# A change to a kernel

A Trainium2 kernel in raw Bass. Each change is traced through the code before it is run; then its result is given, and at the end why.

## The inputs

From the reference program:

~~~python
D_MODEL = 1024
BATCH = 1
SEQ = 512
DEPTH = 2
DEC_BATCH = 8
DEC_SEQ = 1
PAST_LEN = 2048
PAGE_SIZE = 128
N_A_LAYERS = DEPTH // 2
N_B_LAYERS = DEPTH - N_A_LAYERS
D_FF = 2816
HG_HEADS = 8
HG_DK = D_MODEL // HG_HEADS
HG_DV = D_MODEL // HG_HEADS
HG_CHUNK = 64
MLA_HEADS = 8
QK_NOPE = 128
QK_ROPE = 64
V_HEAD = 128
KV_RANK = 256
Q_RANK = 384
ROPE_THETA = 10000.0
Q_BLOCK = 128
EPS = 1e-6
SM_SCALE = (QK_NOPE + QK_ROPE) ** -0.5
kernel_name = 'hgrn2_mla_yoco_macaron_step'
_drawn_inputs = setup_inputs
def setup_inputs(seed: int = 0) -> dict:
    key = jax.random.key(seed)
    ks = iter(jax.random.split(key, 40))
    D = D_MODEL
    n_pages = PAST_LEN // PAGE_SIZE
    n_pool = (DEC_BATCH * n_pages * 5) // 4
    def nrm(shape, scale):
        return scale * jax.random.normal(next(ks), shape, jnp.float32)
    def gain(shape):
        return 1.0 + nrm(shape, 0.02)
    page_table = jax.random.permutation(next(ks), n_pool)[: DEC_BATCH * n_pages]
    page_table = page_table.reshape(DEC_BATCH, n_pages).astype(jnp.int32)
    return {
        'x_prompt': nrm((BATCH, SEQ, D), 1.0),
        'x_sample': nrm((DEC_BATCH, DEC_SEQ, D), 1.0),
        'c_prompt': nrm((BATCH, D), 1.0),
        'c_sample': nrm((DEC_BATCH, D), 1.0),
        'state_hgrn': nrm((N_A_LAYERS, DEC_BATCH, HG_HEADS, HG_DK, HG_DV), 0.5),
        'cache_ckv': nrm((n_pool, PAGE_SIZE, KV_RANK), 1.0),
        'cache_krope': nrm((n_pool, PAGE_SIZE, QK_ROPE), 1.0),
        'page_table': page_table,
        'w_ada': nrm((DEPTH, D, 9 * D), 0.5 * D ** -0.5),
        'b_ada': nrm((DEPTH, 9 * D), 0.02),
        'g_norm': gain((DEPTH, 3, D)),
        'w_ffn_gu': nrm((DEPTH, 2, D, 2 * D_FF), D ** -0.5),
        'w_ffn_down': nrm((DEPTH, 2, D_FF, D), D_FF ** -0.5),
        'hg_w_in': nrm((N_A_LAYERS, D, 4 * D), D ** -0.5),
        'hg_lb': nrm((N_A_LAYERS + 1, D), 0.5),
        'hg_g_out': gain((N_A_LAYERS, D)),
        'hg_w_out': nrm((N_A_LAYERS, D, D), D ** -0.5),
        'kv_w_ada': nrm((D, 2 * D), 0.5 * D ** -0.5),
        'kv_b_ada': nrm((2 * D,), 0.02),
        'kv_g_norm': gain((D,)),
        'kv_w_down': nrm((D, KV_RANK + QK_ROPE), D ** -0.5),
        'kv_g_latent': gain((KV_RANK,)),
        'kv_w_uk': nrm((KV_RANK, MLA_HEADS, QK_NOPE), KV_RANK ** -0.5),
        'kv_w_uv': nrm((KV_RANK, MLA_HEADS, V_HEAD), KV_RANK ** -0.5),
        'q_w_down': nrm((N_B_LAYERS, D, Q_RANK), D ** -0.5),
        'q_g_norm': gain((N_B_LAYERS, Q_RANK)),
        'q_w_up': nrm((N_B_LAYERS, Q_RANK, MLA_HEADS, QK_NOPE + QK_ROPE), Q_RANK ** -0.5),
        'attn_w_out': nrm((N_B_LAYERS, MLA_HEADS * V_HEAD, D), (MLA_HEADS * V_HEAD) ** -0.5),
        'g_final': gain((D,)),
    }
def setup_inputs(seed=0):
    import zlib
    import numpy as np
    out = dict(_drawn_inputs(seed))
    spreads = {}
    factors = {'cache_ckv': 5.157,
     'cache_krope': 8.0,
     'g_norm': 3.114,
     'hg_g_out': 8.0,
     'kv_g_norm': 8.438,
     'kv_g_latent': 8.012,
     'q_g_norm': 8.0,
     'g_final': 2.732,
     'kv_b_ada': 2.759}
    for name, (base, spread) in spreads.items():
        noise = np.random.default_rng([zlib.crc32(name.encode()), seed]).standard_normal(out[name].shape)
        drawn = base * np.exp(spread * noise) if base else spread * noise
        out[name] = __import__('jax').numpy.asarray(drawn.astype(out[name].dtype))
    for name, factor in factors.items():
        out[name] = (out[name] * factor).astype(out[name].dtype)
    return out
~~~

## The kernel

This version passes the check below. Parts that the changes do not touch are left out, as marked.

~~~python
from contextlib import ExitStack, contextmanager
import concourse.bass as bass
from concourse import mybir
F32 = mybir.dt.float32
F32R = mybir.dt.float32r
U32 = mybir.dt.uint32
I32 = mybir.dt.int32
ALU = mybir.AluOpType
ACT = mybir.ActivationFunctionType
AX_X = mybir.AxisListType.X
P = 128
D = 1024
# ... lines 13 to 24 left out
H = 8
# ... lines 26 to 45 left out
C_L0, C_KV, C_L1 = 0, 72, 88
NMOD = 160
V_NORM, V_FINAL, V_KVN, V_LAT, V_Q, V_HG, V_LB = 0, 48, 56, 64, 66, 69, 77
NVEC = 93
# ... lines 50 to 67 left out
class Tally:
    def __init__(self):
        self.n, self.per, self.i = {}, {}, None
    def add(self, key, by=1):
        self.n[key] = self.n.get(key, 0) + by
    def at(self, key, extra=0, times=1):
        v = self.n.get(key, 0) * times + extra
        if self.i is not None and self.per.get(key, 0):
            return self.i * (self.per[key] * times) + v
        return v
    def words(self, k):
        passes = range(self.count if self.i is not None else 1)
        assert len({STREAM[k + n * self.per.get("split", 0)] for n in passes}) == 1, k
        return STREAM[k]
    @contextmanager
    def loop(self, eng, count, per):
        before = dict(self.n)
        with eng.Fori(0, count) as i:
            self.i, self.per, self.count = i, per, count
            yield i
        self.i = None
        for k in list(self.n):
            step = self.n[k] - before.get(k, 0)
# ... lines 91 to 115 stand in the diff
            ("ada", 2, 0), ("ada", 3, 0), ("comb", 0, 0), ("finish", 3, 0)]
def build(nc, a, y_prompt, y_sample, st_prompt, st_sample, ckv_prompt, kr_prompt, ckv_sample, kr_sample):
    ctx = ExitStack()
    with ctx:
        at = [(nc.sbuf_base + 63) // 64 * 64]
        def place(name, shape, dt=F32, where=None):
            words = 1
# ... lines 123 to 150 left out
        vec = place("vec", [P, NVEC])
# ... lines 152 to 161 left out
        low = place("low", [P, 2, H])
# ... lines 163 to 173 left out
        sel = place("sel", [P, H])
# ... lines 175 to 182 left out
        ql = place("ql", [P, RK, NS, H])
        qrs = place("qrs", [ROPE, NS, H])
# ... lines 185 to 192 left out
        end = nc.sbuf_usable_end
# ... lines 194 to 205 left out
        (og, gg, qs, fg, kk, vv), e3 = group(
            ar, ("og", [P, H, NT], F32), ("gg", [P, H, NT], F32), ("qs", [P, 2, NT], F32), ("fg", [P, 2, NT], F32),
            ("kk", [P, 2, NT], F32), ("vv", [P, 2, NT], F32))
        (sgs, s1), e19 = group(scr, ("sgs", [P, 2, NT], F32), ("s1", [P, NT], F32))
        sgx, s2 = sgs[:, 0, :], sgs[:, 1, :]
# ... lines 211 to 213 left out
        (o_hi, o_lo), _ = group(ar, ("o_hi", [P, H, NT], F32R), ("o_lo", [P, H, NT], F32R))
# ... lines 215 to 230 left out
        (srow, pts, ctr, ol_hi, ol_lo, qpad), e11 = group(
            scr, ("srow", [P, 512], F32), ("pts", [P, 4, P], F32), ("ctr", [P, 4, 256], F32),
            ("ol_hi", [P, RK, NS, H], F32R), ("ol_lo", [P, RK, NS, H], F32R), ("qpad", [P, 2, 4, GW], F32))
# ... lines 234 to 236 left out
        (smx, snb, ssum, qdup, dup, snew), e16 = group(
            small, ("smx", [P, NS], F32), ("snb", [P, NS], F32), ("ssum", [P, NS], F32), ("qdup", [P, NS, H], F32),
            ("dup", [ROPE, P], F32), ("snew", [GW, NS], F32))
        (tm, tnew, dm, em, den, rden, wn, wnz, wts, selw), e17 = group(
            ar, ("tm", [NS, GW], F32), ("tnew", [NS, GW], F32), ("dm", [NS, CG + 1, GW], F32),
            ("em", [NS, CG + 1, GW], F32), ("den", [NS, CG, GW], F32), ("rden", [NS, GW], F32), ("wn", [NS, GW], F32),
            ("wnz", [NS, NS, H], F32), ("wts", [P, NS], F32), ("selw", [P, NS, H], F32))
# ... lines 244 to 249 left out
        assert max(e0, e1, e3, e7, e8, e10, e12, e18) <= end, (ar, end, e0, e1, e3, e7, e8, e10, e12, e18)
# ... lines 251 to 278 left out
        chain = sem("vector_step")
# ... lines 280 to 291 left out
        head_sq = sem("head_squared")
        head_root = sem("head_root_taken")
        head_root_s = sem("head_sample_root_taken")
        head_hi = sem("head_normed")
# ... lines 296 to 401 left out
        def _(sp):
# ... lines 403 to 423 left out
            def ada(view, col, s):
                columns(view, col, D, ADA_K * s, ADA_K)
# ... lines 426 to 511 left out
        def _(pool):
# ... lines 513 to 522 left out
            pool.dma_start(vrow[V_Q:V_HG, :], rows_of(a["q_g_norm"][0])).then_inc(s_in, 16)
            pool.dma_start(vrow[V_HG:V_LB, :], rows_of(a["hg_g_out"][0])).then_inc(s_in, 16)
# ... lines 525 to 534 left out
            def head_out(h, q):
                pool.wait_ge(st_done, T.at("head", 1))
                pool.nop(nofuse=True)
                pool.dma_start(st_p_v[bass.ds(h, 1)].rearrange("a k v -> (a k) v"), st[:, 3, :]).then_inc(st_out, 16)
                pool.wait_ge(ss_done, T.at("head", 3, 2))
# ... lines 540 to 542 left out
                pool.wait_ge(st_out, T.at("head", 16, 16))
                pool.sem_inc(st_free, 1)
                pool.wait_ge(ss_out[q], T.at(f"head{q}", 16, 16))
                pool.wait_ge(outs_read, T.at("head", 1))
# ... lines 547 to 578 left out
            pool.wait_ge(o_read, H)
            for b in range(1, NS):
                pages(b)
            pool.wait_ge(st_out, 16 * H)
# ... lines 583 to 587 left out
        def _(pe):
# ... lines 589 to 612 left out
            def ada(slab):
                k0 = T.n.get("slot", 0)
                turns = LAND * (k0 // RAW + 1)
                if T.i is not None:
                    turns = T.i * (LAND * T.per["slot"] // RAW) + turns
                pe.wait_ge(landed[k0 % RAW], turns)
                if slab == 0 and (T.n.get("ada", 0) or T.i is not None):
                    pe.wait_ge(rows_copied, T.at("ada"))
                w = raw[k0 % RAW][:].rearrange("p (k n) -> p k n", k=ADA_K)
                for kk in range(ADA_K):
                    k = ADA_K * slab + kk
                    for g in range(CG):
                        mm = pe.matmul(ps[g * GW:(g + 1) * GW, 6, 0:ADA_W], scz[:, k, :],
                                       w[:, kk, g * ADA_W:(g + 1) * ADA_W], start=(k == 0), stop=(k == KD - 1),
                                       tile_position=(0, g * GW))
                mm.then_inc(slot_used, 1)
                T.add("slot")
                if slab == ADA_S - 1:
                    T.add("ada")
            def ada_comb():
                pe.wait_ge(rows_copied, T.at("ada"))
                if T.n.get("comb", 0) or T.i is not None:
                    pe.wait_ge(mods_added, T.at("comb"))
# ... lines 636 to 731 left out
            def ffn(l, j, xh, xl, hid, stats=True, beside=None):
                due = False
                for half, mn in ((0, MFA), (1, MFB)):
# ... lines 735 to 748 left out
                    for m in range(by_hand):
                        hidden(xh, xl, half == 0 and not rounds and m == 0, due and m == 0, not rounds and m == 0, stats)
                        due = due and m > 0
                    if left > by_hand:
                        with T.loop(pe, (left - by_hand) // 4, {"slot": 4, "lo": 4, "up": 4}):
# ... lines 754 to 768 left out
            def out_tile(c, k, k0):
# ... lines 770 to 775 left out
                mm = tile(c % 2, HIDDEN, hi[:, k - k0, col:col + P], lo[:, k - k0, col:col + P], o_hi[:, k, :], o_lo[:, k, :],
# ... lines 777 to 781 left out
            def second_out():
# ... lines 783 to 785 left out
                pe.wait_ge(head_hi, H)
# ... lines 787 to 792 left out
            def hgrn_step(events, q, first):
# ... lines 794 to 799 left out
                for kind, j, n in events:
# ... lines 801 to 833 left out
                    elif kind == "first_out":
                        for idx in range(j, j + n):
                            c, k = divmod(idx, 4)
                            if idx == 0:
                                pe.wait_ge(i_read, T.at("proj"))
                                pe.wait_ge(head_hi, 4)
# ... lines 840 to 844 left out
                    elif kind == "ada":
                        ada(j)
                    elif kind == "comb":
                        ada_comb()
                    elif kind == "stat":
                        pe.wait_ge(head_sq, T.at("ns", 1))
                        out, done = att()
                        pe.matmul(out, ones[:], s1[:, 0:NP], start=True, stop=True).then_inc(done, 1)
                        T.add("ns")
                    elif kind == "stats":
                        out, done = att()
                        pe.matmul(out[:, 0:NS], ones[:], s1[:, NP:NT], start=True, stop=True).then_inc(done, 1)
                    elif kind == "vt":
                        out, done = att()
                        pe.wait_ge(v_ready, T.at("head", 1))
                        pe.wait_ge(fk_done, T.at("head", 1))
                        pe.wait_ge(q_ready, T.at("head", 1))
# ... lines 862 to 864 left out
                    elif kind == "level":
                        if j:
                            pe.wait_ge(level_ready, T.at("level", j))
# ... lines 868 to 872 left out
                    elif kind == "outer":
# ... lines 874 to 878 left out
                    elif kind == "kt":
                        pe.wait_ge(level_ready, T.at("level", 8))
                        T.add("level", 8)
# ... lines 882 to 885 left out
                    elif kind == "state":
# ... lines 887 to 892 left out
                    elif kind == "out":
                        out, done = att()
                        for c in range(4):
                            s = slice(c * P, (c + 1) * P)
                            if c == 1:
                                pe.wait_ge(st_done, T.at("head", 1))
# ... lines 899 to 902 left out
                    elif kind == "outs":
                        out, done = att()
                        pe.wait_ge(ss_done, T.at("head", 3, 2))
# ... lines 906 to 908 left out
                        if j:
                            mm = pe.matmul(out[:, NS:2 * NS], ones[:], s1[:, NP:NT], start=True, stop=True)
                        mm.then_inc(done, 1)
                    elif kind == "end":
                        T.add("head")
# ... lines 914 to 928 left out
            for s in range(ADA_S):
                ada(s)
# ... lines 931 to 933 left out
            pe.transpose(ps[:, 5, 256:256 + NMOD - C_L1], brow1[:], ident[0:NMOD - C_L1, 0:NMOD - C_L1]
                         ).then_inc(start_t, 1)
            ada_comb()
            for s in range(ADA_S):
                ada(s)
            ada_comb()
# ... lines 940 to 949 stand in the diff
            second_out()
            ffn(0, 1, hn_hi, hn_lo, hidden_a)
            hi, lo = slabs(KD, 256)
            split()
            pe.wait_ge(x_upd, T.at("res", 1))
            z_end, slot_end = fresh_pair(hi, lo, hn_hi, hn_lo, True, (x_upd, T.at("res", 2)))
# ... lines 956 to 1122 left out
            pe.wait_ge(o_read, H)
            pe.wait_ge(qd_ready, 1)
            pe.matmul(ps[:, 3, 0:NS * H], dup[:], qrs[:].rearrange("p b h -> p (b h)"), start=True, stop=True
                      ).then_inc(qd_made, 1)
            def new_scores():
                for b in range(NS):
                    o = ps[0:H, 7, b:b + 1]
# ... lines 1130 to 1204 left out
            for r in range(RK):
# ... lines 1206 to 1208 left out
                for b in range(NS):
                    mm = pe.matmul(ps[:, 6, r * 64 + b * H:r * 64 + (b + 1) * H], ol_all[:, b, rp], selw[:, b, :],
# ... lines 1211 to 1215 left out
            for h in range(H):
# ... lines 1217 to 1249 left out
        def _(act):
            T = Tally()
            def split_hi():
# ... lines 1253 to 1256 left out
                if n:
                    r = k % RAW
                    turns = LAND * (k // RAW + 1)
                    if T.i is not None:
                        turns = T.i * (LAND * T.per["split"] // RAW) + turns
# ... lines 1262 to 1264 left out
            def ada(slab):
                split_hi()
                if slab == ADA_S - 1:
                    act.wait_ge(slot_used, T.at("slot", 1))
                    if T.n.get("ada", 0) or T.i is not None:
                        act.wait_ge(comb_done, T.at("ada"))
                    act.activation(rows[:], ps[:, 6, 0:ADA_W], ACT.Copy).then_inc(rows_copied, 1)
                    T.add("ada")
                T.add("slot")
# ... lines 1274 to 1280 left out
            def take_root(n, out, dst):
                act.wait_ge(stats_done, T.at("sq"))
                act.activation(two(dst), pair[out], ACT.Sqrt, scale=1.0 / (n * P), bias=eps[:, 0:1]).then_inc(root_done, 1)
# ... lines 1284 to 1291 left out
            def x_root_of():
                act.wait_ge(x_stats, T.at("xn", 1, 2))
                act.activation(root8[:], ps[:, 5, NP - HT:HT], ACT.Sqrt, scale=1.0 / D, bias=eps[:, 0:1]).then_inc(x_root_s, 1)
                act.wait_ge(x_stats, T.at("xn", 2, 2))
                act.activation(two(root[:]), pair[2], ACT.Sqrt, scale=1.0 / D, bias=eps[:, 0:1]).then_inc(x_root, 1)
                T.add("xn")
            def scaled(c, xh):
                if c == 0:
                    act.wait_ge(amod_done, T.at("norm", 1))
                    T.add("norm")
                act.activation(xh[:, c, 0:NP], x[:, c, 0:NP], ACT.Copy, scale=amod[:, c, 0:1]).then_inc(aff_done, 1)
# ... lines 1303 to 1311 left out
            def ffn(l, j, xh=None, stats=True, beside=None):
                for half, mn in ((0, MFA), (1, MFB)):
                    rounds = ADA_ROUNDS[l, j][half]
                    for n in range(rounds):
                        for m in range(ADA_S):
                            hidden(stats and half == 0 and n == 0 and m == 0)
                            ada(m)
                            if beside is not None and half == 0 and n == 0:
                                beside(m)
                    for m in range(mn - ADA_S * rounds):
                        hidden(stats and half == 0 and rounds == 0 and m == 0)
                    for c in range(KD):
                        split_hi()
                        T.add("slot")
                        if half and c % 2:
                            for n in (c - 1, c):
                                x_square(n, updated(n))
                                if xh is not None:
                                    scaled(n, xh)
                                else:
                                    act.activation(yt[:, n, :], x[:, n, :], ACT.Copy, scale=vec[:, V_FINAL + n:V_FINAL + n + 1]
                                                   ).then_inc(y_done, 1)
                    T.add("res", KD)
            def out_projection(xh):
                for c in range(0, KD, 2):
                    split_hi()
                    T.add("slot")
                    for n in (c, c + 1):
                        x_square(n, updated(n))
                        scaled(n, xh)
                T.add("res", KD)
            def second_out(xh):
                for c in range(KD):
# ... lines 1345 to 1348 left out
                    scaled(c, xh)
                T.add("res", KD)
            def hgrn_step(events, q, h):
# ... lines 1352 to 1356 left out
                for kind, j, n in events:
                    if kind in ("tiles", "fresh"):
                        if j in (0, LATE) or n == 16:
                            split_hi()
                        for c in range(4):
# ... lines 1362 to 1368 left out
                            elif c == 1:
                                act.wait_ge(f_read, T.at("proj", 1))
                                act.activation(s2, s1[:], ACT.Sigmoid, scale=-1.0, bias=bcol[:, 2:3])
                                act.activation(s1[:], s1[:], ACT.Sigmoid, bias=bcol[:, 1:2]).then_inc(f_sig, 1)
# ... lines 1373 to 1379 left out
                    elif kind == "finish" and j == 3:
# ... lines 1381 to 1384 left out
                        act.activation(sgx.unsqueeze(1), gg[:, bass.ds(hn, 1), :], ACT.Sigmoid, bias=bcol[:, 4:5]
# ... lines 1386 to 1388 left out
                        if j in (0, 24):
                            split_hi()
                        if j in (14, 28):
                            T.add("slot")
                        if j == 28:
                            T.add("res", KD)
                    elif kind == "ada":
                        ada(j)
                    elif kind == "square":
                        act.wait_ge(fk_done, T.at("proj", 0 if j else 1))
                        if j == 2:
                            act.wait_ge(head_hi, H - 1)
                            for b in range(2):
                                act.wait_ge(att_read[b], T.at(f"att{b}", 1))
                        act.nop(nofuse=True)
                        act.activation(s1[:].unsqueeze(1), og[:, bass.ds(h if j == 2 else h - 1, 1), :], ACT.Square
                                       ).then_inc(head_sq, 1)
                        T.add("ns")
                    elif kind == "stat":
                        src, done, count, read = att()
                        act.wait_ge(done, count)
                        act.activation(s2[:, 0:NP], src, ACT.Sqrt, scale=1.0 / P, bias=eps[:, 0:1]).then_inc(read, 1)
# ... lines 1411 to 1413 left out
                    elif kind == "stats":
                        src, done, count, read = att()
                        act.wait_ge(done, count)
                        act.activation(s2[:, NP:NT], src[:, 0:NS], ACT.Sqrt, scale=1.0 / P, bias=eps[:, 0:1]).then_inc(read, 1)
# ... lines 1418 to 1420 left out
                    elif kind == "vt":
# ... lines 1422 to 1424 left out
                    elif kind == "kt":
# ... lines 1426 to 1428 left out
                    elif kind == "outer":
                        src, done, count, read = att()
                        act.wait_ge(done, count)
                        act.wait_ge(ss_done, T.at("head", j + 1, 2))
                        for b in range(4):
                            t = NP + 4 * j + b
                            mm = act.activation(kvo[:, b, :], src[:, b * P:(b + 1) * P], ACT.Copy, scale=kk[:, q, t:t + 1])
                        mm.then_inc(read, 1)
                    elif kind == "out":
                        src, done, count, read = att()
                        act.wait_ge(done, count)
                        act.activation(og[:, bass.ds(h, 1), 0:NP], src.unsqueeze(1), ACT.Copy).then_inc(read, 1)
                    elif kind == "outs":
                        src, done, count, read = att()
                        act.wait_ge(done, count)
                        if j:
                            act.activation(s2[:, NP:NT], src[:, NS:2 * NS], ACT.Sqrt, scale=1.0 / P, bias=eps[:, 0:1]
                                           ).then_inc(head_root_s, 1)
                        act.activation(og[:, bass.ds(h, 1), NP:NT], src[:, 0:NS].unsqueeze(1), ACT.Copy).then_inc(read, 1)
# ... lines 1448 to 1450 left out
                    elif kind == "end":
                        T.add("head")
                    elif kind in ("level", "state"):
# ... lines 1454 to 1467 left out
            act.activation(vec[:], ps[:, 5, 0:NVEC], ACT.Copy).then_inc(start_c, 1)
# ... lines 1469 to 1471 left out
            act.activation(low[:, 1, :], low[:, 0, :], ACT.Sigmoid, scale=-1.0).then_inc(low_done, 1)
            act.wait_ge(low_done, 1)
            act.activation(low[:, 0, :], low[:, 0, :], ACT.Sigmoid).then_inc(low_done, 1)
            for s in range(ADA_S):
                ada(s)
            act.wait_ge(x_placed, KD + 1)
            for c in range(KD):
                scaled(c, hn_hi)
            for s in range(ADA_S):
                ada(s)
            for c in range(KD):
# ... lines 1483 to 1493 stand in the diff
            def biased(n, dst):
                act.wait_ge(z_read, n + 1)
                act.activation(dst, dst, ACT.Identity, bias=bcol[:, n % 3:n % 3 + 1]).then_inc(z_ready, 1)
            split_hi()
            x_root_of()
            split_hi()
            for c in range(4):
                scaled(c, hnb_hi)
            biased(0, z[:, 0, :])
            biased(1, z[:, 1, :])
            for c in range(4, KD):
                scaled(c, hnb_hi)
# ... lines 1506 to 1548 left out
            for hp in range(4):
# ... lines 1550 to 1570 left out
                for u in range(10):
# ... lines 1572 to 1575 left out
                    if u < 8:
# ... lines 1577 to 1582 left out
                        act.activation(pp[:, w % 3, 0:n], src[:, 0:n], ACT.Exp, bias=nb[:, w:w + 1], scale=SM_SCALE,
# ... lines 1584 to 1596 left out
            def weights(b):
                act.wait_ge(smax_done, b + 1)
                act.activation(srow[:], ps[:, 3, :], ACT.Exp, bias=snb[:, b:b + 1], scale=SM_SCALE,
# ... lines 1600 to 1615 left out
            act.activation(em[:], dm[:], ACT.Exp, scale=SM_SCALE).then_inc(rescaled, 1)
# ... lines 1617 to 1619 left out
            def copy_y(w):
# ... lines 1621 to 1624 left out
                act.activation(ynat[:, t, c] if t < 4 else yns[:, c], ps[0:n, 4 + w % 4, :], ACT.Copy,
                               scale=rtok[0:n, t, 0:1]).then_inc(y_copied[0], 1)
            act.wait_ge(y_sums, 1)
            act.activation(rtok[:, 0:4, :], ps[:, 0, 0:8].rearrange("p (t a) -> p t a", a=2), ACT.Sqrt, scale=1.0 / D,
                           bias=eps[:, 0:1])
            act.activation(rtok[0:NS, 4, :], ps[0:NS, 0, 8:10], ACT.Sqrt, scale=1.0 / D, bias=eps[0:NS, 0:1]
# ... lines 1631 to 1635 left out
        def _(dve):
            T = Tally()
            def link(ins):
                ins.then_inc(chain, 1)
                T.add("chain")
                dve.wait_ge(chain, T.at("chain"))
# ... lines 1642 to 1656 left out
            def add_mods(col):
                dve.wait_ge(comb_done, T.at("comb", 1))
                for b in range(2):
                    cols = mods[:, bass.ds(col, 8), :].rearrange("p (g b) s -> p g b s", b=2)
                    added = bias[:, bass.ds(col, 8)].rearrange("p (g b) -> p g b", b=2)
                    ins = dve.tensor_tensor(cols[:, :, b, :],
                                            ps[:, 7, b * P:(b + 1) * P].rearrange("p (g s) -> p g s", g=CG)[:, :, 0:SEQS],
                                            added[:, :, b].unsqueeze(2).broadcast_to([P, CG, SEQS]), ALU.add)
                ins.then_inc(mods_added, 1)
                T.add("comb")
# ... lines 1667 to 1669 left out
            def split_act(src, hi, lo, done=None):
                link(dve.tensor_copy(hi, src))
                ins = dve.tensor_tensor(lo, src, hi, ALU.subtract)
                if done is not None:
                    ins.then_inc(done, 1)
# ... lines 1675 to 1682 left out
            def make_gate(base, factor):
                dve.wait_ge(mods_added, T.at("comb"))
# ... lines 1685 to 1688 left out
            def factors(base, gain):
                dve.wait_ge(mods_added, T.at("comb"))
# ... lines 1691 to 1694 left out
                dve.wait_ge(amod_done, T.at("norm"))
            def shifts(base, xh, xl):
                dve.wait_ge(mods_added, T.at("comb"))
# ... lines 1698 to 1703 left out
            def scaled(c, xh, xl):
# ... lines 1705 to 1713 left out
            def norm(xh, xl):
                T.add("xn")
                dve.wait_ge(x_root_s, T.at("xn"))
                link(dve.reciprocal(rs8[:], root8[:]))
                samples(xh, xl)
                dve.wait_ge(x_root, T.at("xn"))
                dve.reciprocal(rstd[:, 0:NP], root[:, 0:NP])
                link(dve.memset(rstd[:, NP:NT], 1.0))
            def column(n, m):
                return dve.tensor_copy(bcol[:, n:n + 1], ps[:, 2 * m + 1, HT:HT + 1])
            def hidden(m, hid, col=None, fresh=None):
# ... lines 1725 to 1727 left out
                if fresh is not None:
                    norm(*fresh)
# ... lines 1730 to 1742 left out
                split_act(hf[:], hi, lo, hid_done)
                T.add("up")
                T.add("slot")
            def residual(c, m, done=None):
# ... lines 1747 to 1753 left out
                xc = x[:, bass.ds(c, 1), :]
                g0 = gate[:, bass.ds(c * SEQS, 1)]
                link(dve.tensor_tensor(t9[:, m, 0:NS], pair[m][:, 1, HT - NS:HT], gate[:, bass.ds(c * SEQS + 1, NS)],
                                       ALU.mult))
                for lo, hi, t in ((0, HT, 0), (HT, NP, 1)):
                    dve.scalar_tensor_tensor(xc[:, :, lo:hi], pair[m][:, t, 0:hi - lo].unsqueeze(1), g0,
                                             xc[:, :, lo:hi], ALU.mult, ALU.add)
                dve.tensor_tensor(xc[:, :, NP:NT], xc[:, :, NP:NT], t9[:, m, 0:NS].unsqueeze(1), ALU.add
                                  ).then_inc(x_upd, 1)
            def prepared(c, xh, xl):
                add_square(c)
                if xh is not None:
                    scaled(c, xh, xl)
            def down(squares, xh=None, xl=None):
# ... lines 1768 to 1779 left out
                if squares and xh is not None:
                    scaled(KD - 1, xh, xl)
# ... lines 1782 to 1815 left out
            def second_out(*following):
# ... lines 1817 to 1826 left out
                scaled(KD - 1, xh, xl)
            def out_projection(gate_base, *following):
# ... lines 1829 to 1840 left out
                scaled(KD - 1, xh, xl)
            def hgrn_step(events, q, h, hnext, ada_col=None):
# ... lines 1843 to 1847 left out
                for kind, j, n in events:
                    if kind in ("tiles", "fresh"):
# ... lines 1850 to 1853 left out
                        for c in range(4):
                            if not j < 8 * (c + 1) <= j + n:
                                continue
                            if c == 0:
                                if kind == "fresh":
                                    norm(hn_hi, hn_lo)
# ... lines 1860 to 1862 left out
                            elif c == 1:
# ... lines 1864 to 1866 left out
                                dve.tensor_tensor(two(s1[:]), pair[1], two(rstd[:]), ALU.mult).then_inc(f_read, 1)
# ... lines 1868 to 1872 left out
                            else:
                                dve.wait_ge(slot_used, T.at("slot", 1))
                                column(4, 1)
                                dve.tensor_tensor(gg[:, bass.ds(hnext, 1), :].rearrange("p a (h n) -> p (a h) n", h=2),
                                                  pair[1], two(rstd[:]), ALU.mult).then_inc(g_read, 1)
                                T.add("slot")
                    elif kind == "finish":
# ... lines 1880 to 1883 left out
                        elif j == 1:
                            dve.wait_ge(f_sig, T.at("proj", 1))
                            lb, ub = low[:, 0, bass.ds(hnext, 1)], low[:, 1, bass.ds(hnext, 1)]
                            dve.tensor_scalar(fg[:, 1 - q, :], s1[:], ub, lb, ALU.mult, ALU.add)
                            dve.tensor_scalar(kk[:, 1 - q, :], s2, ub, None, ALU.mult).then_inc(fk_done, 1)
                        else:
                            dve.wait_ge(act_part, T.at("proj", 2, 2))
                            g = gg[:, bass.ds(hnext, 1), :]
                            dve.scalar_tensor_tensor(g, g, bcol[:, 4:5], sgx.unsqueeze(1), ALU.add, ALU.mult
                                                     ).then_inc(g_ready, 1)
                            T.add("proj")
                    elif kind == "first_out":
                        if j == 0:
                            make_gate(C_L0 + 40, 1.0)
# ... lines 1898 to 1901 left out
                        for c in range(KD):
                            if j <= 4 * c + 3 < j + n:
                                out_chunk(c)
                    elif kind == "ada":
                        ada_slot()
                    elif kind in ("stat", "stats"):
                        att()
# ... lines 1909 to 1925 stand in the diff
                        src, done, count, read = att()
                        dve.wait_ge(done, count)
                        qh, kh, fh = qs[:, q, 0:NP], kk[:, q, 0:NP], fg[:, q, 0:NP]
                        if j == 0:
                            dve.tensor_tensor(qh, qh, fh, ALU.mult).then_inc(level_ready, 1)
                            dve.tensor_tensor(attn[:].rearrange("p (c t) -> p c t", c=4),
                                              src.rearrange("p (c t) -> p c t", c=4),
                                              ident.unsqueeze(1).broadcast_to([P, 4, P]), ALU.mult).then_inc(read, 1)
# ... lines 1934 to 1949 left out
                        dve.copy_predicated(later(attn[:], j).rearrange("p (c b) m -> p c b m", c=4),
                                            picked.unsqueeze(1).broadcast_to([P, 4, P // (2 * m), m]),
                                            later(src, j).rearrange("p (c b) m -> p c b m", c=4)).then_inc(read, 1)
                    elif kind == "state":
                        src, done, count, read = att()
                        dve.wait_ge(done, count)
                        dve.wait_ge(st_free, T.at("head", 1))
# ... lines 1957 to 1963 left out
                        dve.wait_ge(st_done, T.at("head", 1))
                        dve.sem_inc(read, 1)
                    elif kind == "outer":
# ... lines 1967 to 1969 left out
                        if j == 0:
                            dve.wait_ge(ss_in[q], T.at(f"head{q}", 16, 16))
# ... lines 1972 to 1976 left out
                    elif kind in ("vt", "kt", "out", "outs"):
                        att()
                    elif kind == "end":
                        T.add("head")
                        T.add(f"head{q}")
            def small_norm(chunks, n, gain, hi, lo):
# ... lines 1983 to 1985 left out
                for c in range(n):
                    link(dve.scalar_tensor_tensor(chunks[:, c, :], chunks[:, c, :], vec[:, gain + c:gain + c + 1],
                                                  tn[:, 1, :], ALU.mult, ALU.mult))
                    split_act(chunks[:, c, :], hi[:, c, :], lo[:, c, :])
# ... lines 1990 to 1999 left out
            dve.tensor_reduce(sel[:], ident.rearrange("p (g h) -> p h g", g=CG)[:, 0:H, :], AX_X, ALU.add)
# ... lines 2001 to 2006 left out
            dve.tensor_tensor(low[:, 0, :], vec[:, V_LB:V_LB + H], vec[:, V_LB + H:V_LB + 2 * H], ALU.subtract
# ... lines 2008 to 2011 left out
            add_mods(C_L0 + 8)
            factors(C_L0, V_NORM)
            for c in range(KD):
                scaled(c, hn_hi, hn_lo)
            for _ in range(ADA_S):
                ada_slot()
            add_mods(C_L0)
            shifts(C_L0, hn_hi, hn_lo)
            for c in range(KD - 1):
                add_square(c)
            ffn(0, 0, C_L0 + 16, hidden_a, (hn_hi, hn_lo), (C_L0 + 24, V_NORM + 8, hn_hi, hn_lo), C_L0 + 8 * ADA_FIRST)
            dve.wait_ge(s_pt, 16 * SUB)
            dve.wait_ge(lane_done, 1)
            link(dve.tensor_scalar(lane[:], lane[:], SUB - 1, None, ALU.bitwise_and))
            link(dve.tensor_scalar(pt_sb[:], pt_sb[:], float(SUB), None, ALU.mult))
# ... lines 2027 to 2038 stand in the diff
            def latent(n, dst, m):
                if m == 0 and n in (0, 3):
                    dve.wait_ge(z_done, 1 + 2 * (n // 3))
                else:
                    dve.wait_ge(slot_used, T.at("slot", 1))
                    T.add("slot")
# ... lines 2045 to 2049 left out
            norm(hn_hi, hn_lo)
            modulation(C_L1, V_NORM + 24, hnb_hi, hnb_lo)
            split_lo()
            for c in range(2):
                scaled(c, hnb_hi, hnb_lo)
            latent(0, z[:, 0, :], 0)
            for c in range(2, 4):
                scaled(c, hnb_hi, hnb_lo)
            latent(1, z[:, 1, :], 1)
            for c in range(4, KD):
                scaled(c, hnb_hi, hnb_lo)
# ... lines 2061 to 2063 left out
            def latents(m):
                if m == 0:
                    dve.wait_ge(st_out, 16 * H)
                    for j in range(2):
                        dve.wait_ge(ss_out[j], 16 * H // 2)
# ... lines 2069 to 2082 left out
            norm(hnb_hi, hnb_lo)
# ... lines 2084 to 2092 left out
            for c in range(QK):
                dve.scalar_tensor_tensor(qz[:, c, :], qz[:, c, :], vec[:, V_Q + c:V_Q + c + 1], tn[:, 1, :],
# ... lines 2095 to 2107 left out
            link(dve.tensor_copy(dup[:].rearrange("p (a n) -> p a n", a=2),
                                 ident[0:ROPE, 0:ROPE].unsqueeze(1).broadcast_to([ROPE, 2, ROPE])))
# ... lines 2110 to 2169 left out
            link(dve.tensor_copy(qdup[:].rearrange("p b h -> p (b h)"), ps[:, 3, 0:NS * H]))
            def sequence_queries(b):
# ... lines 2172 to 2174 left out
                dve.tensor_copy(qpad[:, q, 0:RK, 0:H], ql[:, :, b, :])
                for e in range(2):
                    rp = slice(e * ROPE, (e + 1) * ROPE)
                    ins = dve.tensor_copy(qpad[rp, q, RK + e, 0:H], qdup[rp, b, :])
# ... lines 2179 to 2196 left out
            for b in range(NS):
                maxima(b)
                if b == 0:
                    dve.wait_ge(new_mul, 1)
                    dve.tensor_copy(snew[0:H, :], ps[0:H, 7, 0:NS]).then_inc(sel_ready, 1)
# ... lines 2202 to 2209 left out
            fan = lambda v: v.unsqueeze(1).broadcast_to([NS, CG, GW])
# ... lines 2211 to 2222 left out
            link(dve.tensor_tensor(wnz[:], ident[0:NS, 0:NS].unsqueeze(2).broadcast_to([NS, NS, H]),
                                   wn[:, 0:H].unsqueeze(1).broadcast_to([NS, NS, H]), ALU.mult))
            dve.wait_ge(wts_t, 1)
            link(dve.tensor_copy(wts[:], ps[:, 2, 0:NS]))
            dve.tensor_tensor(selw[:], sel[:].unsqueeze(1).broadcast_to([P, NS, H]),
                              wts[:].unsqueeze(2).broadcast_to([P, NS, H]), ALU.mult).then_inc(selw_done, 1)
            dve.wait_ge(olt_done, 1)
            combined = ps[:, 6, 0:RK * NS * H]
            split_act(combined, ol_hi[:].rearrange("p r b h -> p (r b h)"), ol_lo[:].rearrange("p r b h -> p (r b h)"), olsplit)
# ... lines 2232 to 2253 left out
_OUTS = [(1, NP, D), (NS, 1, D), (1, 1, H, P, P), (1, NS, H, P, P), (1, NP, KV), (1, NP, ROPE), (NS, 1, KV),
# ... lines 2255 to 2279 left out
def kernel(**inputs):
# ... lines 2281 to 2291 left out
    outs = [nc.dram_tensor(f"out_{i}", s, _mybir.dt.float32, kind="ExternalOutput").ap() for i, s in enumerate(_OUTS)]
# ... lines 2293 to 2295 left out
~~~

## The check

Each version is built for the chip and then run in the instruction-level simulator with its race detector on. The run must end, and the outputs must be finite and agree with the reference within bounds. A version can fail by a data race, a semaphore race, a deadlock, NaN or inf, wrong values, a read of memory that it has not written, or a refusal by the build. The simulator fills memory that was never written with NaN and refuses most reads of bytes that still belong to an earlier tile.

## Change 1, to the kernel above

~~~diff
--- before.py
+++ after.py
@@ -91,25 +91,29 @@
             assert step == per.get(k, 0), (k, step, per.get(k, 0))
             self.n[k] = before.get(k, 0) + count * step
         self.per = {}
-def hgrn_events(slab, normed=True):
+def hgrn_events(slab, normed=True, scaled=True):
     t = lambda a, n: [("tiles", a, n)]
     g = lambda kind, j=0: [(kind, j, 0)]
     ada = lambda j: g("ada", slab + j)
     norm = lambda kind: g(kind) if normed else []
+    scale = lambda kind: g(kind, 2) if scaled else []
     comb = g("comb") if slab == ADA_S - 2 else []
-    return (g("vt") + t(0, 3) + g("level", 0) + t(3, 3) + g("level", 1) + t(6, 3) + g("level", 2) + g("finish", 0)
+    return (g("vt") + t(0, 3) + g("level", 0) + scale("scale") + t(3, 3) + g("level", 1) + scale("gain") + t(6, 3)
+            + g("level", 2) + scale("halves") + g("finish", 0)
             + t(9, 3) + g("level", 3) + t(12, 2) + g("outer", 0) + t(14, 2) + ada(0) + g("level", 4) + g("finish", 1)
-            + norm("square") + t(16, 2) + g("level", 5) + t(18, 2) + g("outer", 1) + t(20, 2) + g("level", 6) + t(22, 2)
-            + norm("stat") + g("level", 7) + t(24, 2) + g("outs", normed) + g("kt") + t(26, 2) + g("state")
-            + t(28, 2) + norm("invert") + g("out") + t(30, 2) + ada(1) + comb + g("finish", 3) + norm("apply") + g("end"))
+            + norm("square") + t(16, 2) + g("level", 5) + t(18, 2) + g("outer", 1) + t(20, 2) + g("level", 6) + norm("stat") + t(22, 2)
+            + g("level", 7) + t(24, 2) + g("outs", normed) + g("kt") + t(26, 2) + g("state")
+            + t(28, 2) + norm("invert") + g("out") + t(30, 2) + ada(1) + comb + g("finish", 3) + g("end"))
 def last_events():
     t = lambda a, n: [("first_out", a, n)]
     g = lambda kind, j=0: [(kind, j, 0)]
-    return (g("vt") + t(0, 2) + g("level", 0) + t(2, 2) + g("level", 1) + t(4, 2) + g("level", 2) + t(6, 2)
+    norm = lambda j: g("scale", j) + g("gain", j) + g("halves", j)
+    return (g("vt") + t(0, 2) + g("level", 0) + g("scale", 2) + t(2, 2) + g("level", 1) + g("gain", 2) + t(4, 2) + g("level", 2)
+            + g("halves", 2) + t(6, 2)
             + g("level", 3) + t(8, 2) + g("outer", 0) + t(10, 2) + g("level", 4) + g("square", 1) + t(12, 2) + g("level", 5)
-            + t(14, 2) + g("ada", 2) + g("outer", 1) + t(16, 2) + g("level", 6) + t(18, 2) + g("stat") + g("level", 7)
-            + g("outs", True) + t(20, 2) + g("kt") + t(22, 2) + g("state") + g("invert") + g("out") + g("apply")
-            + t(24, 2) + g("end") + g("square", 2) + t(26, 2) + g("stat") + g("stats") + g("invert") + g("apply", 2) + t(28, 4)
+            + t(14, 2) + g("ada", 2) + g("outer", 1) + t(16, 2) + g("level", 6) + g("stat") + t(18, 2) + g("level", 7)
+            + g("outs", True) + t(20, 2) + g("kt") + t(22, 2) + g("state") + g("invert") + g("out") + norm(1)
+            + t(24, 2) + g("end") + g("square", 2) + t(26, 2) + g("stat") + g("stats") + g("invert") + norm(0) + t(28, 4)
             + g("ada", 3) + g("comb"))
 def project_events():
     return [("fresh", 0, 16), ("finish", 0, 0), ("ada", 0, 0), ("ada", 1, 0), ("finish", 1, 0), ("tiles", 16, 16),
@@ -940,10 +944,12 @@
             pe.wait_ge(x_placed, KD + 1)
             ffn(0, 0, hn_hi, hn_lo, hidden_a)
             hgrn_step(project_events(), 1, True)
-            hgrn_step(hgrn_events(0, False), 0, False)
+            hgrn_step(hgrn_events(0, False, False), 0, False)
+            hgrn_step(hgrn_events(2, True, False), 1, False)
+            hgrn_step(hgrn_events(0), 0, False)
             per = {"slot": 8, "lo": 4, "ada": 1, "comb": 1, "proj": 2, "att": 32, "att0": 16, "att1": 16, "level": 16,
                    "head": 2, "ns": 2}
-            with T.loop(pe, 3, per):
+            with T.loop(pe, 2, per):
                 for q in (1, 0):
                     hgrn_step(hgrn_events(2 * q), q, False)
             hgrn_step(last_events(), 1, False)
@@ -1483,11 +1489,13 @@
                 x_square(c)
             ffn(0, 0, hn_hi)
             hgrn_step(project_events(), 1, None)
-            hgrn_step(hgrn_events(0, False), 0, 0)
+            hgrn_step(hgrn_events(0, False, False), 0, 0)
+            hgrn_step(hgrn_events(2, True, False), 1, 1)
+            hgrn_step(hgrn_events(0), 0, 2)
             per = {"slot": 8, "split": 8, "ada": 1, "proj": 2, "att": 32, "att0": 16, "att1": 16, "head": 2, "ns": 2}
-            with T.loop(act, 3, per) as i:
+            with T.loop(act, 2, per) as i:
                 for q in (1, 0):
-                    hgrn_step(hgrn_events(2 * q), q, i * 2 + (2 - q))
+                    hgrn_step(hgrn_events(2 * q), q, i * 2 + (4 - q))
             hgrn_step(last_events(), 1, 7)
             second_out(hn_hi)
             ffn(0, 1, hn_hi)
@@ -1909,17 +1917,18 @@
                     elif kind == "invert":
                         dve.wait_ge(head_root, T.at("ns", 1))
                         dve.reciprocal(s2[:, 0:NP], s2[:, 0:NP])
-                    elif kind == "apply":
-                        n = h if j == 2 else h - 1
+                    elif kind == "scale":
                         dve.wait_ge(head_root_s, T.at("ns", 1))
                         link(dve.reciprocal(s2[:, NP:NT], s2[:, NP:NT]))
-                        head = bass.ds(n, 1)
-                        link(dve.tensor_tensor(s1[:].unsqueeze(1), og[:, head, :], s2.unsqueeze(1), ALU.mult))
-                        link(dve.scalar_tensor_tensor(s1[:].unsqueeze(1), s1[:].unsqueeze(1), vec[:, bass.ds(n + V_HG, 1)],
-                                                      gg[:, head, :], ALU.mult, ALU.mult))
+                        link(dve.tensor_tensor(s1[:].unsqueeze(1), og[:, bass.ds(h - j, 1), :], s2.unsqueeze(1), ALU.mult))
+                        T.add("ns")
+                    elif kind == "gain":
+                        link(dve.scalar_tensor_tensor(s1[:].unsqueeze(1), s1[:].unsqueeze(1),
+                                                      vec[:, bass.ds(h - j + V_HG, 1)], gg[:, bass.ds(h - j, 1), :],
+                                                      ALU.mult, ALU.mult))
+                    elif kind == "halves":
                         dve.nop(nofuse=True)
-                        split_act(s1[:].unsqueeze(1), o_hi[:, head, :], o_lo[:, head, :], head_hi)
-                        T.add("ns")
+                        split_act(s1[:].unsqueeze(1), o_hi[:, bass.ds(h - j, 1), :], o_lo[:, bass.ds(h - j, 1), :], head_hi)
                     elif kind == "comb":
                         add_mods(ada_col)
                     elif kind == "level":
@@ -2027,12 +2036,14 @@
             dve.tensor_tensor(idx[:], pt_sb[:], lane[:].broadcast_to([P, NS]), ALU.add).then_inc(idx_ready, 1)
             dve.wait_ge(s_tab, 16)
             hgrn_step(project_events(), 1, None, 0, C_L0 + 56)
-            hgrn_step(hgrn_events(0, False), 0, 0, 1)
+            hgrn_step(hgrn_events(0, False, False), 0, 0, 1)
+            hgrn_step(hgrn_events(2, True, False), 1, 1, 2, C_L0 + 64)
+            hgrn_step(hgrn_events(0), 0, 2, 3)
             per = {"slot": 8, "split": 8, "hi": 4, "comb": 1, "proj": 2, "att": 32, "att0": 16, "att1": 16, "head": 2,
                    "head0": 1, "head1": 1, "ns": 2, "chain": 30}
-            with T.loop(dve, 3, per) as i:
+            with T.loop(dve, 2, per) as i:
                 for q in (1, 0):
-                    hgrn_step(hgrn_events(2 * q), q, i * 2 + (2 - q), i * 2 + (3 - q), i * 8 + (C_L0 + 64))
+                    hgrn_step(hgrn_events(2 * q), q, i * 2 + (4 - q), i * 2 + (5 - q), i * 8 + (C_L0 + 72))
             hgrn_step(last_events(), 1, 7, None, C_L1)
             second_out(C_L0 + 48, V_NORM + 16, hn_hi, hn_lo)
             ffn(0, 1, C_L0 + 64, hidden_a, (hn_hi, hn_lo), (C_KV, V_KVN, hn_hi, hn_lo), C_L1 + 8)
~~~

### Trace

1. The hunks, in order.
   - `hgrn_events`: gains `scaled`. Event "apply" becomes "scale", "gain" and "halves" of head `h - 2`, after levels 0, 1 and 2 of the following step. "stat" moves before `t(22, 2)`. Buffers: `s1`, `s2`, `og`, `gg`, `o_hi`, `o_lo`.
   - `last_events`: the trio with j=2 early, `norm(1)` in place of the first apply, `norm(0)` in place of the second.
   - PE, act and dve drivers: two more steps unrolled, loop of 3 becomes 2, with new head and `ada_col` indices.
   - dve `hgrn_step`: "apply" split in three, with `T.add("ns")` moved into "scale".

2. Head indices. Act in the loop uses `i * 2 + (4 - q)`: i=0 gives 3, 4; i=1 gives 5, 6. Unrolled steps are 0, 1, 2 and the last step is 7. Scale heads: h=2..6 give 0..4; the last step gives 7-2=5, 7-1=6, 7-0=7. All eight heads occur once, so `head_hi` ends at 8, which `pe.wait_ge(head_hi, H)` needs. At the first `first_out` tile the wait is `head_hi, 4`; five halves precede the last step. Closed.

3. `ada_col`. Unrolled h=1 uses `C_L0 + 64`; the loop uses `i * 8 + (C_L0 + 72)`, so 72 and 80; the last uses `C_L1`, 88. The old loop gave 64, 72, 80. The h=2 step has slab 0, so `comb` is empty (if `ADA_S` is 4, as the slab pairs 0/2 imply) and its missing column is unused. Closed.

4. Loop tallies. Per pair: "ns" is 2 (two scale events). Links per head: one reciprocal, one multiply, one gain, one in `split_act`, four as in the old apply, so "chain" 30 stands. Peeling one pair shifts "slot" by 8, the loop's own period, so ring phases keep. Closed by `assert step == per.get(k, 0)`.

5. The "ns" count on dve. h=1: invert waits `head_root` ≥ 1 with ns=0. h=2: scale waits `head_root_s` ≥ 1 and ns becomes 1; invert then waits 2. h=6: scale takes ns to 5, invert waits 6. Last: scale 2 waits 6, ns=6; invert waits 7; `norm(1)` waits 7, ns=7; second invert and `norm(0)` wait 8. Each matches the act's "square" count. No deadlock from these counts.

6. Moving "stat". Is the order of `att()` turns altered? "tiles" events take no `att()` in the printed code. The order stays level 6, stat, level 7 on PE, act and dve. In the last list it is the same. Closed.

7. Does anything overwrite `s2` between invert and the deferred scale? "finish" 3 on act writes `sgx = sgs[:, 0, :]`, while `s2` is `sgs[:, 1, :]`. The next printed writer of `s2` is the f sigmoid, which waits `f_read`, T.at("proj", 1). That increment is on the dve at `t(14, 2)`, behind scale, which is linked. Act's lines for c == 0 are left out. Closed on the printed lines.

8. Do squares in `s1` get overwritten early? Scale waits `head_root_s`; act increments it in "outs" after PE's `done`, which ends the read of `s1[:, NP:NT]`. The stat read of `s1[:, 0:NP]` precedes on PE, and its result is waited through `head_root`. Closed.

9. New lifetime of `s1`, looped steps. Scale writes `s1` after level 0, gain rewrites it after level 1, halves reads it after level 2. Act's writers of `s1` are the f sigmoid, after `f_read`, and "square", after `act.wait_ge(fk_done, T.at("proj", 0 if j else 1))`. There j=0, so the wait is for this step's `fk_done`, incremented in dve "finish" 1. The dve's program places halves before `t(14, 2)` and "finish" 1; the Trainium skill gives the vector queue as strict FIFO, and the link waits cover the `s1` writes and the hi copy. Ordered.

10. New lifetime of `s1`, last step. The same trio runs with j=2 for head 5. Act then runs `("square", 1)`, which writes `s1` from `og[:, h - 1]`. Here j=1, so the wait is T.at("proj", 0): `fk_done` at 8, from the project step plus the seven steps 0..6. The last step has no "finish" events, so that count was reached in step 6. The wait therefore says nothing about scale, gain or halves of the last step.

11. Does anything else order act's square after the dve's halves? Act's last-step events before it are "vt", "first_out" parts (`split_hi` at j=0), levels that only take an `att()` turn, and "outer" 0.
   - "outer" 0 waits `ss_done`, T.at("head", 1, 2) = 2·7+1 = 15. PE's use of 3 in the "outs" wait shows this to be a value two below the end of this head, so a prior head's count.
   - "outer" 0 also waits PE's `done`. The `att` tallies split into att0 and att1, so two banks alternate: vt, level 0, level 1, level 2, level 3, outer 0. PE's outer 0 reuses level 2's bank and needs at most level 2's `read`.
   - PE's level 3 needs `level_ready` up to 3, which by count comes from dve levels 0 to 2.
   - PE's tile 8 of `first_out` reuses pair 0, read by dve's `out_chunk(0)` at `t(2, 2)`. Pair 1, read at `t(6, 2)`, is needed only at tile 12, after outer 0.

12. On the dve the order is level 2, then `halves`, then `t(6, 2)`, then level 3. Everything act has waited on ends at level 2. So `link(dve.tensor_copy(hi, src))` and `dve.tensor_tensor(lo, src, hi, ALU.subtract)`, both reading `s1`, have no order with `act.activation(s1[:].unsqueeze(1), og[...], ACT.Square)`. The `head_hi` wait in "square" is only for `j == 2`, so it guards the second square, not this one.

13. Was this covered before? Apply of head 5 stood at the end of step 6, ahead of dve level 2 of the last step, so level 2's `read`, PE's outer 0 and act's "outer" carried the order. Placing halves behind level 2 breaks that path by one event. PE's "outer" lines and the body of `att()` are partly left out; a hidden wait there on a later dve event would restore the order, but no printed line shows one.

14. The second square: `act.wait_ge(head_hi, H - 1)` is 7, met by halves of heads 0..6, the last in `norm(1)`. Ordered. `norm(0)` waits `head_root_s` at 8. New operands keep the old engines and memories, with only a shifted index. `o_hi[:, 5]` is written while PE's first tiles, with k from `divmod(idx, 4)`, read heads 0..3. Closed.

15. Weighing. Counts, indices and loop tallies agree, and no cycle of waits appears. One fault stands: in the last step act's write of `s1` by the square of head 6 is unordered with the dve's read of `s1` for head 5's halves. Timing may usually favour the dve, so values could come out right, but the race detector should meet two unordered accesses. The forecast is a data race.

Verdict before the run: it fails with a data race (chance of passing: 13 in 100).

### Result

The version failed with a data race.

~~~text
RaceCondition: Single-core race (core 0)
WRITE(s1_118) without proper synchronization with prior op READ(s1_118) which is DVE instruction #822, but this WRITE is only synchronized with DVE instructions through #820.
Prior Instruction I-19659 : DVE TensorTensor wait:S[vector_step]>=183 out=[dt.float32r@o_lo_124_set+2600:[[4160, 128], [1, 520]]] in=[dt.float32@s1_118_set:[[520, 128], [1, 520]], dt.float32r@o_hi_123_set+2600:[[4160, 128], [1, 520]]] op=AluOpType.subtract  update:S[head_normed]++1
Current Instruction I-17170 : ACT Activation out=[dt.float32@s1_118_set:[[520, 128], [1, 520]]] in=[dt.float32@og_111_set+3120:[[4160, 128], [1, 520]], 0, 1, 0] func=ActivationFunctionType.Square  update:S[head_squared]++1
~~~

## Trying a fix

Step 12 found this fault. The message's WRITE of s1, I-17170 on ACT, is head 6's square; the READ, DVE #822 (I-19659), is the `lo` subtraction of head 5's halves. Synchronization reaches only #820. The j=1 square needs a wait for six `head_hi` increments.

~~~diff
--- before.py
+++ after.py
@@ -1403,6 +1403,7 @@
                     elif kind == "square":
                         act.wait_ge(fk_done, T.at("proj", 0 if j else 1))
+                        if j:
+                            act.wait_ge(head_hi, H - 3 + j)
                         if j == 2:
-                            act.wait_ge(head_hi, H - 1)
                             for b in range(2):
                                 act.wait_ge(att_read[b], T.at(f"att{b}", 1))
~~~

Head 5's subtraction makes the sixth increment, so a wait for 6 orders its read before the square; j=2 still waits for 7. The seventh increment follows this square through its roots, and halves of head 5 need only roots from step 6 and level 2, so no semaphore race or cycle appears. A later race in the last step or in left-out lines could have been hidden; that risk is modest. Chance of passing: 88 in 100.

The patched version passed the check.

The patched version passed, so a wait for 6 at j=1 closes the reported race, and no second fault shows. It was not run on a chip. It is a cure: act's square of head 6 now follows the subtract of head 5. It gives up only an overlap of that square with head 5's halves, which sharing `s1` does not allow. The wait for 7 at j=2 is as before, and no other printed square needs mending.

## Why change 1 failed

The rule is from the message: a write must be ordered after a prior read on another engine. Before the change, head 5's apply stood at the end of step 6, ahead of the last step's level reads, so the path through level 2 and "outer" 0 covered it.

The Trainium skill's overview says that engines run in parallel and that unsynchronised access to the same memory is a real hazard. A chip could therefore square over `s1` while it is still being split; the failing version was not run on one.

The trace in hindsight. Steps 10 to 12 decided it, and they hold. Step 7 is false for the last step in "The next printed writer of `s2` is the f sigmoid": `last_events` has no "tiles", so the next printed act writer there is "stat", into `s2[:, 0:NP]`. It harms nothing, because scale of head 5 lies before level 2, and in the patched version that "stat" also follows the new wait. Step 13's doubt about a hidden wait in the left-out "outer" and `att()` lines is settled by the message: none there carries the order past level 2. Steps 7 and 11 leaned on left-out lines. The patched version passed, so they hid no second fault that the check can find.

To carry over. When a consumer of a shared scratch buffer is moved to a later event, recheck the other engine's next write of that buffer in every schedule, the epilogue included, where the wait used in the loop may already be met by an earlier step.
